# A change to a kernel

A Trainium2 kernel in raw Bass for eight cores. Each change is traced through the code before it is run; then its result is given, and at the end why.

## The inputs

From the reference program:

~~~python
D_MODEL = 1024
BATCH = 8
SEQ = 2048
DEPTH = 2
DEC_BATCH = 128
DEC_SEQ = 1
PAST_LEN = 8192
PAGE_SIZE = 128
N_A_LAYERS = DEPTH // 2
N_B_LAYERS = DEPTH - N_A_LAYERS
N_DENSE = (DEPTH + 1) // 2
N_MOE = DEPTH // 2
CONV_WIDTH = 31
CONV_CTX = CONV_WIDTH - 1
HEAD_DIM = 64
N_HEADS = D_MODEL // HEAD_DIM
N_KV_HEADS = 4
GROUP = N_HEADS // N_KV_HEADS
WINDOW = 128
BLOCK = WINDOW
D_FF = 2816
N_EXPERTS = 8
TOP_K = 2
D_EXPERT = 3584
PLE_DIM = 256
EPS = 1e-6
kernel_name = 'yoco_conformer_swa_sink_moe_decode_step'
def setup_inputs(seed: int = 0) -> dict:
    key = jax.random.key(seed)
    ks = iter(jax.random.split(key, 64))
    f32 = jnp.float32
    def nrm(shape, scale):
        return jax.random.normal(next(ks), shape, f32) * scale
    def gain(shape):
        return 1.0 + nrm(shape, 0.02)
    qd = N_HEADS * HEAD_DIM
    kvd = N_KV_HEADS * HEAD_DIM
    return {
        'x_prompt': nrm((BATCH, SEQ, D_MODEL), 1.0),
        'x_sample': nrm((DEC_BATCH, DEC_SEQ, D_MODEL), 1.0),
        'state_conv': nrm((N_A_LAYERS, DEC_BATCH, CONV_CTX, D_MODEL), 0.5),
        'cache_k': nrm((DEC_BATCH, WINDOW, N_KV_HEADS, HEAD_DIM), 1.0),
        'cache_v': nrm((DEC_BATCH, WINDOW, N_KV_HEADS, HEAD_DIM), 1.0),
        'p_prompt': nrm((DEPTH, BATCH, SEQ, PLE_DIM), 1.0),
        'p_sample': nrm((DEPTH, DEC_BATCH, DEC_SEQ, PLE_DIM), 1.0),
        'norm_mix': gain((DEPTH, D_MODEL)),
        'norm_ffn': gain((DEPTH, D_MODEL)),
        'norm_ple': gain((DEPTH, D_MODEL)),
        'conv_w_pw1': nrm((N_A_LAYERS, D_MODEL, 2 * D_MODEL), D_MODEL ** -0.5),
        'conv_b_pw1': nrm((N_A_LAYERS, 2 * D_MODEL), 0.02),
        'conv_w_dw': nrm((N_A_LAYERS, CONV_WIDTH, D_MODEL), CONV_WIDTH ** -0.5),
        'conv_b_dw': nrm((N_A_LAYERS, D_MODEL), 0.02),
        'conv_ln_g': gain((N_A_LAYERS, D_MODEL)),
        'conv_ln_b': nrm((N_A_LAYERS, D_MODEL), 0.02),
        'conv_w_pw2': nrm((N_A_LAYERS, D_MODEL, D_MODEL), D_MODEL ** -0.5),
        'conv_b_pw2': nrm((N_A_LAYERS, D_MODEL), 0.02),
        'norm_kv': gain((D_MODEL,)),
        'w_k': nrm((D_MODEL, kvd), D_MODEL ** -0.5),
        'w_v': nrm((D_MODEL, kvd), D_MODEL ** -0.5),
        'k_norm': gain((HEAD_DIM,)),
        'w_q': nrm((N_B_LAYERS, D_MODEL, qd), D_MODEL ** -0.5),
        'q_norm': gain((N_B_LAYERS, HEAD_DIM)),
        'sinks': nrm((N_B_LAYERS, N_HEADS), 0.5),
        'w_o': nrm((N_B_LAYERS, qd, D_MODEL), qd ** -0.5),
        'ffn_w_gate': nrm((N_DENSE, D_MODEL, D_FF), D_MODEL ** -0.5),
        'ffn_w_up': nrm((N_DENSE, D_MODEL, D_FF), D_MODEL ** -0.5),
        'ffn_w_down': nrm((N_DENSE, D_FF, D_MODEL), D_FF ** -0.5),
        'moe_w_router': nrm((N_MOE, D_MODEL, N_EXPERTS), D_MODEL ** -0.5),
        'moe_b_router': nrm((N_MOE, N_EXPERTS), 0.01),
        'moe_w_gate': nrm((N_MOE, N_EXPERTS, D_MODEL, D_EXPERT), D_MODEL ** -0.5),
        'moe_w_up': nrm((N_MOE, N_EXPERTS, D_MODEL, D_EXPERT), D_MODEL ** -0.5),
        'moe_w_down': nrm((N_MOE, N_EXPERTS, D_EXPERT, D_MODEL), D_EXPERT ** -0.5),
        'ple_w_gate': nrm((DEPTH, D_MODEL, D_MODEL), D_MODEL ** -0.5),
        'ple_w_proj': nrm((DEPTH, PLE_DIM, D_MODEL), PLE_DIM ** -0.5),
    }
~~~

## The kernel

This version passes the check below. Parts that the changes do not touch are left out, as marked.

~~~python
import numpy as np
import concourse.bass as bass
import concourse.mybir as mybir
from concourse.bass_utils import run_bass_kernel_spmd
F32 = mybir.dt.float32
BF16 = mybir.dt.bfloat16
AF = mybir.ActivationFunctionType
ALU = mybir.AluOpType
AX = mybir.AxisListType
NCORES = 8
D = 1024
SEQ = 2048
NS = 16
NT = SEQ + NS
TT = [(0, 512), (512, 512), (1024, 512), (1536, 512), (2048, NS)]
DFF = 2816
DEX = 3584
NEXP = 8
EPS = 1e-6
ATT_PIPE = 1
C_ID, C_ONESM, C_BLK, C_ONES, C_MC, C_MP, C_SEL4, C_SELE = 0, 128, 256, 384, 512, 1024, 1536, 1540
C_LT, C_I8 = 2564, 2692
NCONST = 2700
CAP = 640
ROWS = 17 * 128
def make_consts():
# ... lines 27 to 38 left out
    c[:, C_MC:C_MC + 512] = np.tile(mc, (1, 4))
    c[:, C_MP:C_MP + 512] = np.tile(mp, (1, 4))
# ... lines 41 to 49 left out
    def __init__(self, excl=False):
        self.w = None
        self.rs = {}
        self.excl = excl
class Sched:
    def __init__(self, nc, pre="sem_"):
        self.nc = nc
        self.pre = pre
        self.E = {"pe": nc.tensor, "act": nc.scalar, "dve": nc.vector, "pool": nc.gpsimd, "sp": nc.sync}
        self.semh = {}
        self.cnt = {}
        self.waited = {e: {} for e in self.E}
        for e in self.E:
            self.semh[e] = nc.alloc_semaphore(pre + e)
            self.cnt[e] = 0
    def _sem(self, key):
        if key not in self.semh:
            self.semh[key] = self.nc.alloc_semaphore(self.pre + key)
            self.cnt[key] = 0
    def wait(self, e, key, val):
        if val <= self.waited[e].get(key, 0):
            return
        self.E[e].wait_ge(self.semh[key], val)
        self.waited[e][key] = val
# ... lines 74 to 92 left out
    def mark(self, tok, r, w):
        k, v = tok
        for res in r:
            if v > res.rs.get(k, 0):
                res.rs[k] = v
        for res in w:
            res.w = tok
            res.rs = {}
    def op(self, e, fn, r=(), w=()):
        xr = [x for x in r if x.excl]
        if xr:
            r = [x for x in r if not x.excl]
            w = list(w) + xr
        self.deps(e, r, w)
        inst = fn(self.E[e])
        self.cnt[e] += 1
        inst.then_inc(self.semh[e], 1)
        self.mark((e, self.cnt[e]), r, w)
    def dma(self, q, out, in_, sem, r=(), w=()):
        self._sem(sem)
        self.deps(q, r, w)
        inst = self.E[q].dma_start(out=out, in_=in_)
        self.cnt[sem] += 16
        inst.then_inc(self.semh[sem], 16)
        self.mark((sem, self.cnt[sem]), r, w)
    def barrier(self, engines=("pe", "act", "dve", "pool", "sp")):
        for e in engines:
            for k in list(self.semh.keys()):
                if k == e:
                    continue
                self.wait(e, k, self.cnt[k])
    def finish(self):
        for k in list(self.semh.keys()):
            if k != "sp":
                self.wait("sp", k, self.cnt[k])
def build(stage=99, dbg=False):
    nc = bass.Bass("TRN2", target_bir_lowering=False)
    S = Sched(nc)
    def din(name, shape):
        return nc.dram_tensor(name, list(shape), F32, kind="ExternalInput").ap()
    def dout(name, shape):
        return nc.dram_tensor(name, list(shape), F32, kind="ExternalOutput").ap()
# ... lines 135 to 152 left out
    XG = nc.dram_tensor("xg_rows", [NEXP * ROWS, D], BF16).ap()
    YD = nc.dram_tensor("y_rows", [NEXP * ROWS, D], F32).ap()
    HD = nc.dram_tensor("h_rows", [NT, D], F32).ap()
    CNTD = nc.dram_tensor("cnt_row", [1, 9], mybir.dt.int32).ap()
    HALF = CAP // 2
    NB = CAP // 128
    ARENA = 212800
    arena = nc.alloc_sbuf_tensor("arena", [128, ARENA // 4], F32)
    def view(off, shape, dt=F32, p0=0):
        esz = 2 if dt == BF16 else 4
        n = 1
        for s_ in shape[1:]:
            n *= s_
        nb_ = n * esz
        assert off % 4 == 0 and nb_ % 4 == 0 and off + nb_ <= ARENA, (off, nb_)
        ap = arena[p0:p0 + shape[0], off // 4:(off + nb_) // 4]
        if dt != F32:
            ap = ap.bitcast(dt)
        if len(shape) == 3:
            ap = ap.rearrange("p (a b) -> p a b", a=shape[1])
        elif len(shape) == 4:
            ap = ap.rearrange("p (a b c) -> p a b c", a=shape[1], b=shape[2])
        return ap
    OFF_HT = 0
    OFF_XN = 66048
    OFF_C = 99072
    OFF_SQ = 111360
    OFF_TMP = 119552
    OFF_PH = 131840
# ... lines 182 to 186 left out
    def calloc(shape, dt=F32):
        esz = 4 if dt == F32 else 2
        n = 1
        for s_ in shape[1:]:
            n *= s_
        nb_ = ((n * esz + 31) // 32) * 32
        v = view(co[0], shape, dt)
        co[0] += nb_
        assert co[0] <= OFF_SQ
        return v
    ident = calloc([128, 128])
# ... lines 198 to 205 left out
    NPT = 106
    PT = calloc([128, NPT])
# ... lines 208 to 214 left out
    epsc = calloc([128, 1])
    halo = calloc([128, 8, 30])
    pcs = calloc([128, 8, 16])
    const_r = Res()
# ... lines 219 to 225 left out
    def ntmp():
        i = tmpi[0] % 6
        tmpi[0] += 1
        return i
    banks = [nc.alloc_psum_tensor("pb%d" % i, [128, 512], F32) for i in range(8)]
    b_r_ = [Res(excl=True) for _ in range(8)]
    bi = [0]
    reserved = set()
    def nb(hold=False):
        while True:
            i = bi[0] % 8
            bi[0] += 1
            if i not in reserved:
                break
        if hold:
            reserved.add(i)
        return i
    pho = [OFF_PH]
    def palloc(shape, dt=F32):
        esz = 4 if dt == F32 else 2
        n = 1
        for s_ in shape[1:]:
            n *= s_
        nb_ = ((n * esz + 31) // 32) * 32
        v = view(pho[0], shape, dt)
        pho[0] += nb_
        assert pho[0] <= ARENA, pho[0]
        return v
    def new_phase():
        S.barrier()
        pho[0] = OFF_PH
    P_NMIX = [0, 8]; P_NFFN = [16, 24]; P_NPLE = [32, 40]
    P_B1A, P_B1G, P_BDW, P_LNG, P_LNB, P_B2, P_NKV, P_QN, P_KN = 48, 56, 64, 72, 80, 88, 96, 104, 105
    def pcol(i):
        return PT[:, i:i + 1]
# ... lines 261 to 277 left out
    def rows(v):
        return v.rearrange("(c p) -> c p", p=128)
# ... lines 280 to 294 left out
        nr = (j1 - j0) * 8
# ... lines 296 to 308 left out
    def mmgroup(bk, ncols, pairs, r, prow=128):
        def fn(e):
            last = None
            for i, (l, rr) in enumerate(pairs):
                last = e.matmul(banks[bk][0:prow, 0:ncols], l, rr, start=(i == 0), stop=(i == len(pairs) - 1))
            return last
        S.op("pe", fn, r=list(r) + [b_r_[bk]][:0], w=[b_r_[bk]])
    def rsqrt(dst, src, r, wres, scale=1.0):
        S.op("act", lambda e: e.activation(out=dst, in_=src, func=AF.Sqrt, bias=epsc[0:dst.shape[0], 0:1], scale=scale), r=list(r) + [const_r], w=[wres])
        S.op("dve", lambda e: e.reciprocal(out=dst, in_=dst), w=[wres])
    def norm_tile(t, gbase, src=None):
        s0, n = TT[t]
        S.op("act", lambda e: e.activation(out=sq[:, :, 0:n], in_=hT[:, :, s0:s0 + n], func=AF.Square),
# ... lines 322 to 327 left out
        for c in range(8):
            S.op("dve", lambda e: e.scalar_tensor_tensor(out=xn[:, c, s0:s0 + n], in0=hT[:, c, s0:s0 + n], scalar=pcol(gbase + c),
                                                        in1=rs[:, 0:n], op0=ALU.mult, op1=ALU.mult),
                 r=[hT_r[c][t], tmp_r[ti], const_r], w=[xn_r[c][t]])
    def wload(dst, src, sem, res):
        S.dma("pool", dst, src, sem, w=[res])
    def kc_view(W):
        return W.rearrange("(c p) f -> p c f", p=128)
    def dump_dbg():
        S.barrier()
        S.dma("sp", dbg_o, arena[:, 0:8 * NT], "dbg")
        S.finish()
    xst = [palloc([128, D]), palloc([128, D])]
    xst_r = [Res(), Res()]
    for blk in range(17):
# ... lines 343 to 350 left out
        for half in range(2):
            bk = nb()
            def fn(e):
                last = None
                for j in range(4):
                    c = half * 4 + j
                    last = e.transpose(out=banks[bk][:, j * nr:(j + 1) * nr], in_=xst[i][0:nr, c * 128:(c + 1) * 128], identity=ident[0:nr, 0:nr])
                return last
# ... lines 359 to 470 left out
            def fdg(e):
                last = None
                for j in range(12):
                    last = e.activation(out=Dg[:, j, :], in_=identb, func=AF.Copy, scale=PTw[:, j, c:c + 1])
                return last
# ... lines 476 to 548 left out
    def swiglu_prep(first):
        sets = []
        for i in range(3):
            sets.append((palloc([128, 8, 256], BF16), palloc([128, 8, 256], BF16), palloc([128, 2, 1024], BF16), Res(), Res()))
        hact = [palloc([128, 2, NT], BF16), palloc([128, 2, NT], BF16)]
        for n_, (Wg, Wu, Wd, f0) in enumerate(first[:3]):
            sg_, su_, sd_, rgu, rd = sets[n_]
            wload(sg_, kc_view(Wg)[:, :, f0:f0 + 256], "wgu%d" % n_, rgu)
            wload(su_, kc_view(Wu)[:, :, f0:f0 + 256], "wgu%d" % n_, rgu)
            wload(sd_, Wd[f0:f0 + 256, :].rearrange("(c p) d -> p c d", p=128), "wd%d" % n_, rd)
        return sets, hact
    def swiglu_stream(blocks, gate_fn, prep):
        NSET = 3
        sets, hact = prep
        TT = [(0, 413), (413, 413), (826, 413), (1239, 413), (1652, 412)]
        hact_r = [[[Res() for _ in TT] for _ in range(2)] for _ in range(2)]
# ... lines 565 to 568 left out
        def load(n_):
            Wg, Wu, Wd, f0, _ = blocks[n_]
            sg_, su_, sd_, rgu, rd = sets[n_ % NSET]
            wload(sg_, kc_view(Wg)[:, :, f0:f0 + 256], "wgu%d" % (n_ % NSET), rgu)
            wload(su_, kc_view(Wu)[:, :, f0:f0 + 256], "wgu%d" % (n_ % NSET), rgu)
            wload(sd_, Wd[f0:f0 + 256, :].rearrange("(c p) d -> p c d", p=128), "wd%d" % (n_ % NSET), rd)
# ... lines 575 to 595 left out
        def down_group(n_, c, t):
            s0, n = TT[t]
            sg_, su_, sd_, rgu, rd = sets[n_ % NSET]
            hb = hact[n_ % 2]
            bk = nb()
            mmgroup(bk, n, [(sd_[:, fc, c * 128:(c + 1) * 128], hb[:, fc, s0:s0 + n]) for fc in range(2)],
                    r=[rd] + [hact_r[n_ % 2][fc][t] for fc in range(2)])
            S.op("dve", lambda e: e.tensor_tensor(out=hT[:, c, s0:s0 + n], in0=hT[:, c, s0:s0 + n], in1=banks[bk][:, 0:n], op=ALU.add),
                 r=[b_r_[bk]], w=[hT_r[c][t]])
# ... lines 605 to 644 left out
        pst = [palloc([128, 256]), palloc([128, 256])]
# ... lines 646 to 648 left out
        for blk in range(17):
# ... lines 650 to 657 left out
            def fn(e):
                last = None
                for j in range(2):
                    last = e.transpose(out=banks[bk][:, j * nr:(j + 1) * nr], in_=pst[i][0:nr, j * 128:(j + 1) * 128], identity=ident[0:nr, 0:nr])
                return last
# ... lines 663 to 714 left out
    def headnorm_a(bk, n):
        t1, t2 = ntmp(), ntmp()
        S.op("act", lambda e: e.copy(out=tmps[t1][:, 0:n], in_=banks[bk][:, 0:n]), r=[b_r_[bk]], w=[tmp_r[t1]])
        si_ = sqi[0] % 8
        sqi[0] += 1
        S.op("act", lambda e: e.activation(out=sq[:, si_, 0:n], in_=banks[bk][:, 0:n], func=AF.Square), r=[b_r_[bk], sq_r], w=[sqs_r[si_]])
        return (t1, t2, si_, n)
    def headnorm_b(st, dst, dst_r, gcol):
        t1, t2, si_, n = st
        b2 = nb()
        mmgroup(b2, n, [(blk64, sq[:, si_, 0:n])], r=[sqs_r[si_], const_r])
        rsqrt(tmps[t2][:, 0:n], banks[b2][:, 0:n], [b_r_[b2]], tmp_r[t2])
        S.op("dve", lambda e: e.scalar_tensor_tensor(out=dst, in0=tmps[t1][:, 0:n], scalar=gcol, in1=tmps[t2][:, 0:n], op0=ALU.mult, op1=ALU.mult),
             r=[tmp_r[t1], tmp_r[t2], const_r], w=dst_r)
# ... lines 729 to 742 left out
    for blk in range(17):
        c0 = blk * 128
        nr = 128 if blk < 16 else NS
# ... lines 746 to 761 left out
    for blk in (15, 16):
        c0 = blk * 128
        nr = 128 if blk < 16 else NS
# ... lines 765 to 776 left out
        src = tmps[t1][0:nr, :].rearrange("p (g u d) -> p g u d", g=4, u=2)[:, :, 0, :]
# ... lines 778 to 792 left out
        for cc in range(2):
# ... lines 794 to 810 left out
    def xalloc(shape, dt=F32):
        esz = 4 if dt == F32 else 2
        n_ = 1
        for s_ in shape[1:]:
            n_ *= s_
        nb_ = ((n_ * esz + 31) // 32) * 32
        v = view(xo[0], shape, dt)
        xo[0] += nb_
        assert xo[0] <= OFF_C
        return v
# ... lines 821 to 825 left out
    KAT = xalloc([128, 4, 4, 128], BF16)
# ... lines 827 to 829 left out
    PA = xalloc([128, 64], BF16)
    PB = xalloc([1, 64], BF16)
# ... lines 832 to 854 left out
    def fnk(e):
        last = None
        for g in range(4):
            last = e.transpose(out=banks[bk].bitcast(BF16)[:, g * NS:(g + 1) * NS], in_=K0s[0:NS, g * 128:(g + 1) * 128], identity=identb[0:NS, 0:NS])
        return last
# ... lines 860 to 864 left out
    def load_v0(sg):
        for si in range(4):
            S.dma("pool", V05[0:1, si, :, 0, :], cv[4 * sg + si, 0:1, :].rearrange("k (g d) -> k g d", d=64), "v0", w=[V0g_r])
        S.op("pool", lambda e: e.tensor_copy(out=V05[0:1, :, :, 1, :], in_=V05[0:1, :, :, 0, :]), w=[V0g_r])
# ... lines 869 to 879 left out
            def fn(e):
                last = None
                for hf in range(2):
                    e.matmul(banks[bSs[hf]][:, 0:256], identb, mk[:, 0:256], start=True, stop=False)
                for j in range(4):
                    c = 2 * g + j // 2
                    hf = j % 2
                    off = 64 * hf
                    jj = j // 2
                    last = e.matmul(banks[bSs[hf]][:, jj * 128:(jj + 1) * 128], kT[off:off + 64, g, kb * 128:(kb + 1) * 128],
                                    qT[off:off + 64, c, q0:q0 + 128], start=False, stop=(jj == 1))
                return last
# ... lines 892 to 902 left out
        def fn2(e):
            last = None
            for idx, (kb, pi) in enumerate(ps_):
                last = e.matmul(banks[bO][:, :], Vd[:, kb, g * 128:(g + 1) * 128], Pt[pi], start=(idx == 0), stop=(idx == len(ps_) - 1))
            return last
        S.op("pe", fn2, r=[Vd_r[kb] for kb, _ in ps_] + [P_r[pi] for _, pi in ps_], w=[b_r_[bO]])
        def fn3(e):
            last = None
            for idx, (kb, pi) in enumerate(ps_):
                last = e.matmul(banks[bD][:, :], ones_b, Pt[pi], start=(idx == 0), stop=(idx == len(ps_) - 1))
            return last
        S.op("pe", fn3, r=[P_r[pi] for _, pi in ps_] + [const_r], w=[b_r_[bD]])
        ti = ntmp()
        def fden(e):
            last = None
            for k in range(4):
                last = e.activation(out=tmps[ti][:, k * 128:(k + 1) * 128], in_=banks[bD][:, k * 128:(k + 1) * 128], func=AF.Identity,
                                    bias=esb2[:, 4 * g + k:4 * g + k + 1])
            return last
        S.op("act", fden, r=[b_r_[bD], const_r], w=[tmp_r[ti]])
        S.op("dve", lambda e: e.reciprocal(out=tmps[ti], in_=tmps[ti]), w=[tmp_r[ti]])
        for half in range(2):
# ... lines 925 to 946 left out
    for sg in range(4):
        KA, VA = KA2[sg % 2], VA2[sg % 2]
        KA_r, VA_r = KA2_r[sg % 2], VA2_r[sg % 2]
        KAr, VAr = KAr_r[sg % 2], VAr_r[sg % 2]
        for hb in range(2):
            bk = nb()
            def fnt(e):
                last = None
                for k in range(8):
                    idx = hb * 8 + k
                    si, g = idx // 4, idx % 4
                    last = e.transpose(out=banks[bk].bitcast(BF16)[:, k * 128:(k + 1) * 128], in_=KA[:, si, g * 128:(g + 1) * 128], identity=identb)
                return last
# ... lines 960 to 964 left out
        def fnsa(e):
            last = None
            for si in range(4):
                s_ = sg * 4 + si
                for h in range(16):
                    g = h // 4
                    c, hf = h // 2, h % 2
                    off = 64 * hf
                    col = si * 8 + c
                    last = e.matmul(banks[bSA[hf]][:, col:col + 1], KAT[off:off + 64, si, g, :], qT[off:off + 64, c, SEQ + s_:SEQ + s_ + 1], start=True, stop=True)
            return last
        S.op("pe", fnsa, r=[KAT_r] + [qT_r[c][16] for c in range(8)], w=[b_r_[bSA[0]], b_r_[bSA[1]]])
        def fnsb(e):
            last = None
            for si in range(4):
                s_ = sg * 4 + si
                for h in range(16):
                    g = h // 4
                    c, hf = h // 2, h % 2
                    off = 64 * hf
                    col = si * 8 + c
                    last = e.matmul(banks[bSB[hf]][0:1, col:col + 1], k0T[off:off + 64, g, s_:s_ + 1], qT[off:off + 64, c, SEQ + s_:SEQ + s_ + 1], start=True, stop=True)
            return last
# ... lines 988 to 996 left out
        def fno(e):
            last = None
            for si in range(4):
                for g in range(4):
                    col = si * 16 + 4 * g
                    e.matmul(banks[bO][:, col:col + 4], VA[:, si, g * 128:(g + 1) * 128], PA[:, col:col + 4], start=True, stop=False)
                    last = e.matmul(banks[bO][:, col:col + 4], V0g[0:1, si, g * 128:(g + 1) * 128], PB[0:1, col:col + 4], start=False, stop=True)
            return last
        S.op("pe", fno, r=[VA_r, VAr, V0g_r, PA_r, PB_r], w=[b_r_[bO]])
        def fnd(e):
            e.matmul(banks[bD][:, 0:64], ones_b, PA, start=True, stop=False)
            return e.matmul(banks[bD][:, 0:64], ones_b[0:1, :], PB[0:1, :], start=False, stop=True)
# ... lines 1009 to 1013 left out
        for half in range(2):
# ... lines 1015 to 1028 left out
    def overflow(cnti, cnt_r):
        if CAP >= NT:
            return
        NCH = (NT - CAP + 127) // 128
# ... lines 1033 to 1046 left out
        done = nc.alloc_semaphore("ov_done")
        go = {en: nc.alloc_semaphore("ov_go_" + en) for en in order if en != "sp"}
        def body(ei, row):
# ... lines 1050 to 1055 left out
            def fx(e):
                last = None
                for c in range(8):
                    last = e.transpose(out=banks[0].bitcast(BF16)[:, c * 128:(c + 1) * 128], in_=xo_[:, c * 128:(c + 1) * 128], identity=identb)
                return last
            S2.op("pe", fx, r=[xo_r], w=[pb_r[0]])
            S2.op("act", lambda e: e.copy(out=xoT, in_=banks[0].bitcast(BF16)[:, :].rearrange("p (c t) -> p c t", c=8)), r=[pb_r[0]], w=[xoT_r])
            for b_ in range(14):
# ... lines 1064 to 1067 left out
                for fc in range(2):
                    k0, k1 = 1 + 2 * fc, 2 + 2 * fc
                    def fg(e):
                        last = None
                        for bk, a_ in ((k0, 0), (k1, 1)):
                            for kc in range(8):
                                f0 = kc * 256 + fc * 128
                                last = e.matmul(banks[bk][:, 0:128], wgb[i][:, a_, f0:f0 + 128], xoT[:, kc, :], start=(kc == 0), stop=(kc == 7))
                        return last
                    S2.op("pe", fg, r=[xoT_r, wg_r[i]], w=[pb_r[k0], pb_r[k1]])
                    S2.op("act", lambda e: e.activation(out=so_, in_=banks[k0][:, 0:128], func=AF.Silu), r=[pb_r[k0]], w=[so_r])
                    S2.op("dve", lambda e: e.tensor_tensor(out=ho[:, b_ * 2 + fc, :], in0=so_, in1=banks[k1][:, 0:128], op=ALU.mult), r=[so_r, pb_r[k1]], w=[ho_r])
            for h_ in range(2):
# ... lines 1081 to 1086 left out
                def fd(e):
                    last = None
                    for fi in range(28):
                        last = e.matmul(banks[5 + h_][:, :], ho[:, fi, :], wdn[:, h_ * 28 + fi, :], start=(fi == 0), stop=(fi == 27))
                    return last
# ... lines 1092 to 1124 left out
    CT = [(b * 128, 128) for b in range(16)] + [(SEQ, NS)]
# ... lines 1126 to 1136 left out
    so = [205952]
    def salloc(shape, dt=F32):
        n_ = 1
        for s_ in shape[1:]:
            n_ *= s_
        v = view(so[0], shape, dt)
        so[0] += ((n_ * (2 if dt == BF16 else 4) + 31) // 32) * 32
        assert so[0] <= ARENA
        return v
    wr = salloc([128, 8, 8], BF16)
    ltb = salloc([128, 128], BF16)
    io8 = salloc([128, 8])
    lg = salloc([128, 17, 8])
    mx = salloc([128, 17, 8])
    ix = salloc([128, 17, 8], mybir.dt.uint32)
    ixf = salloc([128, 17, 2])
    oh1 = salloc([128, 17, 8])
    oh2 = salloc([128, 17, 8])
    selb = salloc([128, 17, 8], BF16)
    cum = salloc([128, 18, 8], BF16)
    rt1 = salloc([128, 4, 8])
    pos1 = salloc([128, 17])
    pos2 = salloc([128, 17])
    slot = [salloc([128, 17], mybir.dt.int32) for _ in range(2)]
    gw = [salloc([128, 17]) for _ in range(2)]
    ssq = salloc([128, 17])
    rsd = salloc([128, 17])
    ssq2 = salloc([128, 17])
    rsd2 = salloc([128, 17])
    cnt = salloc([128, 8])
    cnti = salloc([128, 9], mybir.dt.int32)
    wr_r, lt_r, lg_r, mx_r, ix_r, oh_r, sel_r, cum_r, rt_r, pos_r, cnt_r = [Res() for _ in range(11)]
    slot_r = [[Res() for _ in range(5)] for _ in range(2)]
    gw_r = [Res() for _ in range(5)]
    ssq_r = [Res() for _ in range(17)]
    rsd_r = [Res() for _ in range(17)]
    for i in range(2):
        wload(Wo[:, :, i * 512:(i + 1) * 512], kc_view(w_o)[:, :, i * 512:(i + 1) * 512], "wo", Wo_r)
# ... lines 1175 to 1185 left out
    def load_gu(n):
        e_, b_ = n // 14, n % 14
        i = n % 3
        S.dma("pool", gu[i].rearrange("p a c f -> p (a c f)").rearrange("p (a f) -> p a f", f=2048),
              moe_gu[e_, b_].rearrange("p (a f) -> p a f", f=2048), "gu%d" % i, w=[gu_r[i]])
    def load_wd(e_, h_, q_):
        src = moe_dn[e_, h_].rearrange("p (k f) -> p k f", f=512)[:, q_ * 7:(q_ + 1) * 7, :]
        S.dma("pool", Wd[h_][:, q_ * 7:(q_ + 1) * 7, :], src, "wdn%d%d" % (h_, q_), w=[Wd_r[h_][q_]] + (hT_all if e_ == 0 else []))
    for n in range(3):
        load_gu(n)
    lbank = [None]
    scat_r = []
    def wo_block(blk):
        c0, nr = CT[blk]
        i = blk % 2
        hres = [hT_r[c][blk // 4] for c in range(8)]
        for half in range(2):
            bT = nb()
            def fnt_(e):
                last = None
                for j in range(4):
                    last = e.transpose(out=banks[bT][0:nr, j * 128:(j + 1) * 128], in_=hT[:, half * 4 + j, c0:c0 + nr], identity=ident)
                return last
            S.op("pe", fnt_, r=hres + [const_r], w=[b_r_[bT]])
            bO = nb()
            def fno_(e):
                last = None
                for kc in range(8):
                    last = e.matmul(banks[bO][0:nr, :], qT[:, kc, c0:c0 + nr], Wo[:, kc, half * 512:(half + 1) * 512], start=(kc == 0), stop=(kc == 7))
                return last
            S.op("pe", fno_, r=[Wo_r] + [qT_r[c][blk] for c in range(8)], w=[b_r_[bO]])
            hs = slice(half * 512, half * 512 + 512)
            S.op("act", lambda e: e.copy(out=hst[i][0:nr, hs], in_=banks[bT][0:nr, :]), r=[b_r_[bT]], w=[hst_r[i]])
            S.op("dve", lambda e: e.tensor_tensor(out=hst[i][0:nr, hs], in0=hst[i][0:nr, hs], in1=banks[bO][0:nr, :], op=ALU.add),
                 r=[b_r_[bO]], w=[hst_r[i]])
        S.dma("sp", HD[c0:c0 + nr, :], hst[i][0:nr, :], "hst%d" % i, r=[hst_r[i]], w=[HD_r[blk]])
        S.op("act", lambda e: e.activation(out=xnt[blk][0:nr, :], in_=hst[i][0:nr, :], func=AF.Square, accum_out=ssq[0:nr, blk:blk + 1]),
             r=[hst_r[i]], w=[xnt_r[blk], ssq_r[blk]])
        S.op("act", lambda e: e.activation(out=rsd[0:nr, blk:blk + 1], in_=ssq[0:nr, blk:blk + 1], func=AF.Sqrt, bias=epsc[0:nr, 0:1], scale=1.0 / 1024.0),
             r=[ssq_r[blk], const_r], w=[rsd_r[blk]])
        S.op("dve", lambda e: e.reciprocal(out=rsd[0:nr, blk:blk + 1], in_=rsd[0:nr, blk:blk + 1]), w=[rsd_r[blk]])
        S.op("dve", lambda e: e.scalar_tensor_tensor(out=xnt[blk][0:nr, :], in0=hst[i][0:nr, :], scalar=rsd[0:nr, blk:blk + 1], in1=g2b[0:nr, :],
                                                     op0=ALU.mult, op1=ALU.mult), r=[hst_r[i], rsd_r[blk], g2b_r], w=[xnt_r[blk]])
    def logit_block(blk):
        c0, nr = CT[blk]
        i = blk % 2
        bX = nb()
        def fx(e):
            last = None
            for c in range(8):
                last = e.transpose(out=banks[bX].bitcast(BF16)[:, c * 128:c * 128 + nr], in_=xnt[blk][0:nr, c * 128:(c + 1) * 128], identity=identb[0:nr, 0:nr])
            return last
        S.op("pe", fx, r=[xnt_r[blk], const_r], w=[b_r_[bX]])
# ... lines 1239 to 1244 left out
        def fl(e):
            last = None
            for kc in range(8):
                last = e.matmul(banks[bL][0:nr, j * 8:(j + 1) * 8], xnTb[i][:, kc, 0:nr], wr[:, kc, :], start=(kc == 0), stop=(kc == 7))
            return last
        S.op("pe", fl, r=[xnTb_r[i], wr_r], w=[b_r_[bL]])
    def route_a(T):
        b0, k = 4 * T, (4 if T < 4 else 1)
        nr = 128 if T < 4 else NS
        bL = lbank[0]
        bs = slice(b0, b0 + k)
        S.op("dve", lambda e: e.tensor_tensor(out=lg[0:nr, bs, :], in0=banks[bL][0:nr, 0:8 * k].rearrange("p (b e) -> p b e", e=8),
                                              in1=brb[0:nr].unsqueeze(1).to_broadcast([nr, k, 8]), op=ALU.add), r=[b_r_[bL], const_r], w=[lg_r])
        reserved.discard(bL)
        for b in range(b0, b0 + k):
# ... lines 1260 to 1262 left out
        for q_, oh in ((0, oh1), (1, oh2)):
            S.op("dve", lambda e: e.tensor_tensor(out=oh[0:nr, bs, :], in0=io8[0:nr].unsqueeze(1).to_broadcast([nr, k, 8]),
                                                  in1=ixf[0:nr, bs, q_:q_ + 1].to_broadcast([nr, k, 8]), op=ALU.is_equal), r=[lt_r], w=[oh_r])
        S.op("dve", lambda e: e.tensor_tensor(out=selb[0:nr, bs, :], in0=oh1[0:nr, bs, :], in1=oh2[0:nr, bs, :], op=ALU.add), r=[oh_r], w=[sel_r])
        for b in range(b0, b0 + k):
            if b == 16:
                S.op("dve", lambda e: e.tensor_copy(out=cum[:, 17, :], in_=cum[:, 16, :]), w=[cum_r])
            S.op("dve", lambda e: e.tensor_tensor(out=cum[0:nr, b + 1, :], in0=cum[0:nr, b, :], in1=selb[0:nr, b, :], op=ALU.add), r=[sel_r], w=[cum_r])
        S.op("dve", lambda e: e.tensor_tensor(out=gw[1][0:nr, bs], in0=mx[0:nr, bs, 1], in1=mx[0:nr, bs, 0], op=ALU.subtract), r=[mx_r], w=[gw_r[T]])
        S.op("act", lambda e: e.activation(out=gw[1][0:nr, bs], in_=gw[1][0:nr, bs], func=AF.Exp), w=[gw_r[T]])
        S.op("dve", lambda e: e.tensor_scalar(out=gw[0][0:nr, bs], in0=gw[1][0:nr, bs], scalar1=1.0, scalar2=None, op0=ALU.add), w=[gw_r[T]])
        S.op("dve", lambda e: e.reciprocal(out=gw[0][0:nr, bs], in_=gw[0][0:nr, bs]), w=[gw_r[T]])
        S.op("dve", lambda e: e.tensor_tensor(out=gw[1][0:nr, bs], in0=gw[1][0:nr, bs], in1=gw[0][0:nr, bs], op=ALU.mult), w=[gw_r[T]])
    def route_b(T):
        b0, k = 4 * T, (4 if T < 4 else 1)
        nr = 128 if T < 4 else NS
        bs = slice(b0, b0 + k)
        bR = nb()
        def fr(e):
            last = None
            for j in range(k):
                e.matmul(banks[bR][0:nr, j * 8:(j + 1) * 8], ltb[0:nr, 0:nr], selb[0:nr, b0 + j, :], start=True, stop=False)
                last = e.matmul(banks[bR][0:nr, j * 8:(j + 1) * 8], ones_b[:, 0:nr], cum[:, b0 + j, :], start=False, stop=True)
            return last
        S.op("pe", fr, r=[lt_r, sel_r, cum_r, const_r], w=[b_r_[bR]])
        R3 = banks[bR][0:nr, 0:8 * k].rearrange("p (b e) -> p b e", e=8)
        for q_, (oh, ps) in enumerate(((oh1, pos1), (oh2, pos2))):
            S.op("dve", lambda e: e.tensor_tensor(out=rt1[0:nr, 0:k, :], in0=oh[0:nr, bs, :], in1=R3, op=ALU.mult), r=[oh_r, b_r_[bR]], w=[rt_r])
            S.op("dve", lambda e: e.tensor_reduce(out=ps[0:nr, bs], in_=rt1[0:nr, 0:k, :], axis=AX.X, op=ALU.add), r=[rt_r], w=[pos_r])
            S.op("dve", lambda e: e.scalar_tensor_tensor(out=slot[q_][0:nr, bs], in0=ixf[0:nr, bs, q_], scalar=float(ROWS), in1=ps[0:nr, bs],
                                                         op0=ALU.mult, op1=ALU.add), r=[oh_r, pos_r], w=[slot_r[q_][T]])
        for b in range(b0, b0 + k):
            for q_ in range(2):
# ... lines 1296 to 1304 left out
    for blk in range(17):
# ... lines 1306 to 1321 left out
    xgT = [view(111360 + i * 10240, [128, 8, 640], BF16)[:, :, 0:CAP] for i in range(2)]
    xgT_r = [Res() for _ in range(2)]
    hact = [view(131840 + i * 35840, [128, 28, 640], BF16)[:, :, 0:CAP] for i in range(2)]
    hact_r = [[Res() for _ in range(28)] for _ in range(2)]
    xst_ = [view(90624 + i * 2048, [128, D], BF16) for i in range(4)]
    xst_r_ = [Res() for _ in range(4)]
# ... lines 1328 to 1333 left out
    def load_x(e_, blk):
        i = xi_[0] % 4
        xi_[0] += 1
        r0 = e_ * ROWS + blk * 128
        S.dma("sp", xst_[i], XG[r0:r0 + 128, :], "xld%d" % i, r=scat_r + [xz_r], w=[xst_r_[i]])
        return i
    def tr_x(e_, blk, i):
        bX = nb()
        def fx(e):
            last = None
            for c in range(8):
                last = e.transpose(out=banks[bX].bitcast(BF16)[:, c * 128:(c + 1) * 128], in_=xst_[i][:, c * 128:(c + 1) * 128], identity=identb)
            return last
        S.op("pe", fx, r=[xst_r_[i], const_r], w=[b_r_[bX]])
        S.op("act", lambda e: e.copy(out=xgT[e_ % 2][:, :, blk * 128:(blk + 1) * 128], in_=banks[bX].bitcast(BF16)[:, :].rearrange("p (c t) -> p c t", c=8)),
             r=[b_r_[bX]], w=[xgT_r[e_ % 2]])
    def gu_unit(e_, b_, fc):
        n = e_ * 14 + b_
        i = n % 3
        X = xgT[e_ % 2]
        W = gu[i]
        fi = b_ * 2 + fc
        for hf in range(2):
            cs = slice(hf * HALF, (hf + 1) * HALF)
            bA, bB = nb(), nb()
            mmgroup(bA, HALF, [(W[:, 0, kc, fc * 128:(fc + 1) * 128], X[:, kc, cs]) for kc in range(8)], r=[gu_r[i], xgT_r[e_ % 2]])
            mmgroup(bB, HALF, [(W[:, 1, kc, fc * 128:(fc + 1) * 128], X[:, kc, cs]) for kc in range(8)], r=[gu_r[i], xgT_r[e_ % 2]])
            k = si_[0] % 3
            si_[0] += 1
            S.op("act", lambda e: e.activation(out=sil[k][:, 0:HALF], in_=banks[bA][:, 0:HALF], func=AF.Silu), r=[b_r_[bA]], w=[sil_r[k]])
            S.op("dve", lambda e: e.tensor_tensor(out=hact[e_ % 2][:, fi, cs], in0=sil[k][:, 0:HALF], in1=banks[bB][:, 0:HALF], op=ALU.mult),
                 r=[sil_r[k], b_r_[bB]], w=[hact_r[e_ % 2][fi]])
    def dn_group(e_, g):
        h_, blk = g // NB, g % NB
        bk = nb()
        mmgroup(bk, 512, [(hact[e_ % 2][:, fi, blk * 128:(blk + 1) * 128], Wd[h_][:, fi, :]) for fi in range(28)],
                r=hact_r[e_ % 2] + Wd_r[h_])
        k = yi[0] % 3
        yi[0] += 1
# ... lines 1373 to 1380 left out
    for blk in range(NB):
        tr_x(0, blk, load_x(0, blk))
    NG = 2 * NB
    for e_ in range(NEXP + 1):
        g = 0
        xl = []
        for b_ in range(14):
            if e_ == NEXP:
                break
            for fc in range(2):
                gu_unit(e_, b_, fc)
                u = b_ * 2 + fc + 1
                while e_ > 0 and g < (u * NG) // 28:
                    dn_group(e_ - 1, g)
                    g += 1
            n = e_ * 14 + b_
            if n + 3 < NEXP * 14:
                load_gu(n + 3)
            if e_ > 0 and 0 <= b_ < 4:
                load_wd(e_ - 1, 1, b_)
            if 8 <= b_ < 12:
                load_wd(e_, 0, b_ - 8)
            if e_ + 1 < NEXP:
                if 7 <= b_ < 7 + NB:
                    xl.append(load_x(e_ + 1, b_ - 7))
                if 8 <= b_ < 8 + NB:
                    tr_x(e_ + 1, b_ - 8, xl[b_ - 8])
        if e_ == NEXP:
            for q_ in range(4):
                load_wd(NEXP - 1, 1, q_)
            Wg = view(66048, [128, 8, 1024], BF16)
            Wp = view(82432, [128, 2, 1024], BF16)
            Wg_r, Wp_r = Res(), Res()
            for i in range(2):
                S.dma("pool", Wg[:, :, i * 512:(i + 1) * 512], kc_view(ple_g[1])[:, :, i * 512:(i + 1) * 512], "pleg%d" % i, w=[Wg_r] + gu_r)
            S.dma("pool", Wp, ple_p[1].rearrange("(c p) d -> p c d", p=128), "plep1", w=[Wp_r] + gu_r)
            while g < NG:
                dn_group(NEXP - 1, g)
                g += 1
    overflow(cnti, cnt_r)
    gpb = view(86528, [128, D])
    gpb_r = Res()
    S.dma("sp", gpb, norm_ple[1:2, :].to_broadcast([128, D]), "gpb", w=[gpb_r] + gu_r)
    fo = [111360]
    def falloc(shape, dt=F32):
        n_ = 1
        for s_ in shape[1:]:
            n_ *= s_
        v = view(fo[0], shape, dt)
        fo[0] += ((n_ * (2 if dt == BF16 else 4) + 31) // 32) * 32
        assert fo[0] <= 167680
        return v
    NC_ = 3
    hb = [falloc([128, D]) for _ in range(NC_)]
    y1 = [falloc([128, D]) for _ in range(NC_)]
    y2 = [falloc([128, D]) for _ in range(NC_)]
    xb = [falloc([128, D], BF16) for _ in range(2)]
    xTb = [falloc([128, 8, 128], BF16) for _ in range(2)]
    pst = [falloc([128, 256]) for _ in range(2)]
    pTb = [falloc([128, 2, 128], BF16) for _ in range(2)]
    sgb = [falloc([128, 512]) for _ in range(3)]
    hb_r, y1_r, y2_r = [[Res() for _ in range(NC_)] for _ in range(3)]
    xb_r, xTb_r, pst_r_, pTb_r = [[Res() for _ in range(2)] for _ in range(4)]
    sgb_r = [Res() for _ in range(3)]
    sgi = [0]
    fin_w = xgT_r + hact_r[0]
    def fetch_h(blk):
        c0, nr = CT[blk]
        i = blk % NC_
        S.dma("sp", hb[i][0:nr, :], HD[c0:c0 + nr, :], "fh%d" % i, r=[HD_r[blk]], w=[hb_r[i]] + (fin_w if blk < NC_ else []))
        j = blk % 2
        src = pp[1, c0:c0 + nr, :] if blk < 16 else psm[1, :, :]
        S.dma("sp", pst[j][0:nr, :], src, "fp%d" % j, w=[pst_r_[j]] + (fin_w if blk < 2 else []))
    def fetch_y(blk):
        c0, nr = CT[blk]
        i = blk % NC_
        T = blk // 4
        for q_, (yy, yr) in enumerate(((y1, y1_r), (y2, y2_r))):
            key = "fy%d%d" % (q_, i)
            S._sem(key)
            rr = [slot_r[q_][T], yz_r] + ywr
            ww = [yr[i]] + (fin_w if blk < NC_ else [])
            S.deps("pool", rr, ww)
            inst = nc.gpsimd.indirect_dma_start(out=yy[i][0:nr, :], out_offset=None, in_=YD[:, :],
                                                in_offset=bass.IndirectOffsetOnAxis(ap=slot[q_][0:nr, blk:blk + 1], axis=0))
            S.cnt[key] += 16
            inst.then_inc(S.semh[key], 16)
            S.mark((key, S.cnt[key]), rr, ww)
    def comb(blk):
        c0, nr = CT[blk]
        i, j = blk % NC_, blk % 2
        T = blk // 4
        for q_, (yy, yr) in enumerate(((y1, y1_r), (y2, y2_r))):
            S.op("dve", lambda e: e.scalar_tensor_tensor(out=hb[i][0:nr, :], in0=yy[i][0:nr, :], scalar=gw[q_][0:nr, blk:blk + 1], in1=hb[i][0:nr, :],
                                                         op0=ALU.mult, op1=ALU.add), r=[yr[i], gw_r[T]], w=[hb_r[i]])
        S.op("act", lambda e: e.activation(out=xb[j][0:nr, :], in_=hb[i][0:nr, :], func=AF.Square, accum_out=ssq2[0:nr, blk:blk + 1]),
             r=[hb_r[i]], w=[xb_r[j], ssq_r[blk]] + (fin_w if blk < 2 else []))
        S.op("act", lambda e: e.activation(out=rsd2[0:nr, blk:blk + 1], in_=ssq2[0:nr, blk:blk + 1], func=AF.Sqrt, bias=epsc[0:nr, 0:1], scale=1.0 / 1024.0),
             r=[ssq_r[blk], const_r], w=[rsd_r[blk]])
        S.op("dve", lambda e: e.reciprocal(out=rsd2[0:nr, blk:blk + 1], in_=rsd2[0:nr, blk:blk + 1]), w=[rsd_r[blk]])
        S.op("dve", lambda e: e.scalar_tensor_tensor(out=xb[j][0:nr, :], in0=hb[i][0:nr, :], scalar=rsd2[0:nr, blk:blk + 1], in1=gpb[0:nr, :],
                                                     op0=ALU.mult, op1=ALU.mult), r=[hb_r[i], rsd_r[blk], gpb_r], w=[xb_r[j]])
    def prep(blk):
        c0, nr = CT[blk]
        j = blk % 2
        bX, bP = nb(), nb()
        def fx(e):
            last = None
            for c in range(8):
                last = e.transpose(out=banks[bX].bitcast(BF16)[:, c * 128:c * 128 + nr], in_=xb[j][0:nr, c * 128:(c + 1) * 128], identity=identb[0:nr, 0:nr])
            return last
        def fp(e):
            last = None
            for c in range(2):
                last = e.transpose(out=banks[bP][:, c * 128:c * 128 + nr], in_=pst[j][0:nr, c * 128:(c + 1) * 128], identity=ident[0:nr, 0:nr])
            return last
        S.op("pe", fp, r=[pst_r_[j], const_r], w=[b_r_[bP]])
        S.op("act", lambda e: e.copy(out=pTb[j][:, :, 0:nr], in_=banks[bP][:, 0:256].rearrange("p (c t) -> p c t", c=2)[:, :, 0:nr]), r=[b_r_[bP]],
             w=[pTb_r[j]] + (fin_w if blk < 2 else []))
        S.op("pe", fx, r=[xb_r[j], const_r], w=[b_r_[bX]])
        S.op("act", lambda e: e.copy(out=xTb[j][:, :, 0:nr], in_=banks[bX].bitcast(BF16)[:, :].rearrange("p (c t) -> p c t", c=8)[:, :, 0:nr]),
             r=[b_r_[bX]], w=[xTb_r[j]] + (fin_w if blk < 2 else []))
    def ple_block(blk):
        c0, nr = CT[blk]
        i, j = blk % NC_, blk % 2
        for half in range(2):
            hs = slice(half * 512, half * 512 + 512)
            bA, bB = nb(), nb()
            def fa(e):
                last = None
                for kc in range(8):
                    last = e.matmul(banks[bA][0:nr, :], xTb[j][:, kc, 0:nr], Wg[:, kc, hs], start=(kc == 0), stop=(kc == 7))
                return last
            def fb(e):
                last = None
                for kc in range(2):
                    last = e.matmul(banks[bB][0:nr, :], pTb[j][:, kc, 0:nr], Wp[:, kc, hs], start=(kc == 0), stop=(kc == 1))
                return last
            S.op("pe", fb, r=[pTb_r[j], Wp_r], w=[b_r_[bB]])
            S.op("pe", fa, r=[xTb_r[j], Wg_r], w=[b_r_[bA]])
            k = sgi[0] % 3
            sgi[0] += 1
            S.op("act", lambda e: e.activation(out=sgb[k][0:nr, :], in_=banks[bA][0:nr, :], func=AF.Sigmoid), r=[b_r_[bA]],
                 w=[sgb_r[k]] + (fin_w if blk < 2 else []))
            S.op("dve", lambda e: e.tensor_tensor(out=sgb[k][0:nr, :], in0=sgb[k][0:nr, :], in1=banks[bB][0:nr, :], op=ALU.mult), r=[b_r_[bB]], w=[sgb_r[k]])
            S.op("pool", lambda e: e.tensor_tensor(out=hb[i][0:nr, hs], in0=hb[i][0:nr, hs], in1=sgb[k][0:nr, :], op=ALU.add), r=[sgb_r[k]], w=[hb_r[i]])
        dst = y[c0:c0 + nr, :] if blk < 16 else ys[:, :]
        S.dma("sp", dst, hb[i][0:nr, :], "fo%d" % i, r=[hb_r[i]])
    fetch_h(0)
    fetch_y(0)
    fetch_h(1)
    fetch_y(1)
    comb(0)
    prep(0)
    for blk in range(17):
        if blk + 2 < 17:
            fetch_h(blk + 2)
            fetch_y(blk + 2)
        if blk + 1 < 17:
            comb(blk + 1)
            prep(blk + 1)
        ple_block(blk)
    S.finish()
    return nc
def _core_inputs(inp, c):
    f = np.ascontiguousarray
    m = {
        "x": f(inp["x_prompt"][c]), "xs": f(inp["x_sample"][c * NS:(c + 1) * NS, 0]),
        "sc": f(inp["state_conv"][0, c * NS:(c + 1) * NS]),
        "ck": f(inp["cache_k"][c * NS:(c + 1) * NS].reshape(NS, 128, 256)),
        "cv": f(inp["cache_v"][c * NS:(c + 1) * NS].reshape(NS, 128, 256)),
        "pp": f(inp["p_prompt"][:, c]), "psm": f(inp["p_sample"][:, c * NS:(c + 1) * NS, 0]),
    }
    return m
def _shared_inputs(inp):
    f = lambda a: np.ascontiguousarray(np.asarray(a, dtype=np.float32))
    return {
        "norm_mix": f(inp["norm_mix"]), "norm_ffn": f(inp["norm_ffn"]), "norm_ple": f(inp["norm_ple"]),
        "w_pw1": f(inp["conv_w_pw1"][0]), "b_pw1": f(inp["conv_b_pw1"][0]), "w_dw": f(inp["conv_w_dw"][0]), "b_dw": f(inp["conv_b_dw"][0]),
        "ln_g": f(inp["conv_ln_g"][0]), "ln_b": f(inp["conv_ln_b"][0]), "w_pw2": f(inp["conv_w_pw2"][0]), "b_pw2": f(inp["conv_b_pw2"][0]),
        "norm_kv": f(inp["norm_kv"]), "w_k": f(inp["w_k"]), "w_v": f(inp["w_v"]), "k_norm": f(inp["k_norm"]).reshape(1, 64),
        "w_q": f(inp["w_q"][0]), "q_norm": f(inp["q_norm"]).reshape(1, 64), "sinks": f(inp["sinks"]).reshape(1, 16), "w_o": f(inp["w_o"][0]),
        "ffn_g": f(inp["ffn_w_gate"][0]), "ffn_u": f(inp["ffn_w_up"][0]), "ffn_d": f(inp["ffn_w_down"][0]),
        "w_r": f(inp["moe_w_router"][0]), "b_r": f(inp["moe_b_router"]).reshape(1, 8),
        "moe_gu": f(np.stack([np.asarray(inp["moe_w_gate"][0]).reshape(NEXP, 8, 128, 14, 256), np.asarray(inp["moe_w_up"][0]).reshape(NEXP, 8, 128, 14, 256)], 0)
                    .transpose(1, 4, 3, 0, 2, 5).reshape(NEXP, 14, 128, 4096)),
        "moe_dn": f(np.asarray(inp["moe_w_down"][0]).reshape(NEXP, 28, 128, 2, 512).transpose(0, 3, 2, 1, 4).reshape(NEXP, 2, 128, 28 * 512)),
        "ple_g": f(inp["ple_w_gate"]), "ple_p": f(inp["ple_w_proj"]),
        "consts": make_consts(),
    }
def kernel(**inputs):
    inp = {k: np.asarray(v) for k, v in inputs.items()}
    nc = build()
    shared = _shared_inputs(inp)
    in_maps = []
    for c in range(NCORES):
        m = dict(shared)
        m.update(_core_inputs(inp, c))
        in_maps.append(m)
    res = run_bass_kernel_spmd(nc, in_maps, core_ids=list(range(NCORES)))
    R = res.results
# ... lines 1582 to 1591 left out
~~~

## The check

Each version is built for the chip and then run in the instruction-level simulator with its race detector on. The run must end, and the outputs must be finite and agree with the reference within bounds. A version can fail by a data race, a semaphore race, a deadlock, NaN or inf, wrong values, a read of memory that it has not written, or a refusal by the build. The simulator fills memory that was never written with NaN and refuses most reads of bytes that still belong to an earlier tile. The race detector takes semaphore waits and drains, with what follows from them, as order. Queue order serves between TensorE's matmuls and transposes, except in the row-tile case below; on another engine it does not order a compute instruction's write after an earlier compute instruction's read, whatever the distance. It also counts as data races, when nothing orders them, two engines on one PSUM bank and 32-partition quadrant, reads included; two matmuls from different row tiles of one tiling mode into one bank and quadrant; and two Pool instructions in which different Q7 cores both read or both write the same 16 partitions, the cores being counted from each operand's start partition. A wait on an engine's compute instruction covers its earlier compute instructions. Most reads of SBUF or PSUM bytes last written under another tensor's name are refused, padding included.

## Change 1, to the kernel above

~~~diff
--- before.py
+++ after.py
@@ -1421,6 +1421,7 @@
     gpb = view(86528, [128, D])
     gpb_r = Res()
     S.dma("sp", gpb, norm_ple[1:2, :].to_broadcast([128, D]), "gpb", w=[gpb_r] + gu_r)
+    S.op("act", lambda e: e.activation(out=gpb, in_=gpb, func=AF.Copy, scale=32.0), w=[gpb_r])
     fo = [111360]
     def falloc(shape, dt=F32):
         n_ = 1
@@ -1428,9 +1429,9 @@
             n_ *= s_
         v = view(fo[0], shape, dt)
         fo[0] += ((n_ * (2 if dt == BF16 else 4) + 31) // 32) * 32
-        assert fo[0] <= 167680
+        assert fo[0] <= 203520
         return v
-    NC_ = 3
+    NC_ = 5
     hb = [falloc([128, D]) for _ in range(NC_)]
     y1 = [falloc([128, D]) for _ in range(NC_)]
     y2 = [falloc([128, D]) for _ in range(NC_)]
@@ -1438,12 +1439,12 @@
     xTb = [falloc([128, 8, 128], BF16) for _ in range(2)]
     pst = [falloc([128, 256]) for _ in range(2)]
     pTb = [falloc([128, 2, 128], BF16) for _ in range(2)]
-    sgb = [falloc([128, 512]) for _ in range(3)]
+    sgb = [falloc([128, 512]) for _ in range(4)]
     hb_r, y1_r, y2_r = [[Res() for _ in range(NC_)] for _ in range(3)]
     xb_r, xTb_r, pst_r_, pTb_r = [[Res() for _ in range(2)] for _ in range(4)]
-    sgb_r = [Res() for _ in range(3)]
+    sgb_r = [Res() for _ in range(4)]
     sgi = [0]
-    fin_w = xgT_r + hact_r[0]
+    fin_w = xgT_r + hact_r[0] + hact_r[1]
     def fetch_h(blk):
         c0, nr = CT[blk]
         i = blk % NC_
@@ -1466,7 +1467,7 @@
             S.cnt[key] += 16
             inst.then_inc(S.semh[key], 16)
             S.mark((key, S.cnt[key]), rr, ww)
-    def comb(blk):
+    def comb_a(blk):
         c0, nr = CT[blk]
         i, j = blk % NC_, blk % 2
         T = blk // 4
@@ -1475,9 +1476,11 @@
                                                          op0=ALU.mult, op1=ALU.add), r=[yr[i], gw_r[T]], w=[hb_r[i]])
         S.op("act", lambda e: e.activation(out=xb[j][0:nr, :], in_=hb[i][0:nr, :], func=AF.Square, accum_out=ssq2[0:nr, blk:blk + 1]),
              r=[hb_r[i]], w=[xb_r[j], ssq_r[blk]] + (fin_w if blk < 2 else []))
-        S.op("act", lambda e: e.activation(out=rsd2[0:nr, blk:blk + 1], in_=ssq2[0:nr, blk:blk + 1], func=AF.Sqrt, bias=epsc[0:nr, 0:1], scale=1.0 / 1024.0),
-             r=[ssq_r[blk], const_r], w=[rsd_r[blk]])
-        S.op("dve", lambda e: e.reciprocal(out=rsd2[0:nr, blk:blk + 1], in_=rsd2[0:nr, blk:blk + 1]), w=[rsd_r[blk]])
+    def comb_b(blk):
+        c0, nr = CT[blk]
+        i, j = blk % NC_, blk % 2
+        S.op("pool", lambda e: e.tensor_scalar(out=rsd2[0:nr, blk:blk + 1], in0=ssq2[0:nr, blk:blk + 1], scalar1=1024.0 * EPS, scalar2=-0.5,
+                                               op0=ALU.add, op1=ALU.pow), r=[ssq_r[blk]], w=[rsd_r[blk]])
         S.op("dve", lambda e: e.scalar_tensor_tensor(out=xb[j][0:nr, :], in0=hb[i][0:nr, :], scalar=rsd2[0:nr, blk:blk + 1], in1=gpb[0:nr, :],
                                                      op0=ALU.mult, op1=ALU.mult), r=[hb_r[i], rsd_r[blk], gpb_r], w=[xb_r[j]])
     def prep(blk):
@@ -1500,9 +1503,10 @@
         S.op("pe", fx, r=[xb_r[j], const_r], w=[b_r_[bX]])
         S.op("act", lambda e: e.copy(out=xTb[j][:, :, 0:nr], in_=banks[bX].bitcast(BF16)[:, :].rearrange("p (c t) -> p c t", c=8)[:, :, 0:nr]),
              r=[b_r_[bX]], w=[xTb_r[j]] + (fin_w if blk < 2 else []))
-    def ple_block(blk):
+    plb = {}
+    def ple_mm(blk):
         c0, nr = CT[blk]
-        i, j = blk % NC_, blk % 2
+        j = blk % 2
         for half in range(2):
             hs = slice(half * 512, half * 512 + 512)
             bA, bB = nb(), nb()
@@ -1518,28 +1522,39 @@
                 return last
             S.op("pe", fb, r=[pTb_r[j], Wp_r], w=[b_r_[bB]])
             S.op("pe", fa, r=[xTb_r[j], Wg_r], w=[b_r_[bA]])
-            k = sgi[0] % 3
+            k = sgi[0] % 4
             sgi[0] += 1
             S.op("act", lambda e: e.activation(out=sgb[k][0:nr, :], in_=banks[bA][0:nr, :], func=AF.Sigmoid), r=[b_r_[bA]],
                  w=[sgb_r[k]] + (fin_w if blk < 2 else []))
+            plb[half] = (bB, k)
+    def ple_out(blk):
+        c0, nr = CT[blk]
+        i = blk % NC_
+        for half in range(2):
+            hs = slice(half * 512, half * 512 + 512)
+            bB, k = plb[half]
             S.op("dve", lambda e: e.tensor_tensor(out=sgb[k][0:nr, :], in0=sgb[k][0:nr, :], in1=banks[bB][0:nr, :], op=ALU.mult), r=[b_r_[bB]], w=[sgb_r[k]])
-            S.op("pool", lambda e: e.tensor_tensor(out=hb[i][0:nr, hs], in0=hb[i][0:nr, hs], in1=sgb[k][0:nr, :], op=ALU.add), r=[sgb_r[k]], w=[hb_r[i]])
+            S.op("dve", lambda e: e.tensor_tensor(out=hb[i][0:nr, hs], in0=hb[i][0:nr, hs], in1=sgb[k][0:nr, :], op=ALU.add), r=[sgb_r[k]], w=[hb_r[i]])
         dst = y[c0:c0 + nr, :] if blk < 16 else ys[:, :]
         S.dma("sp", dst, hb[i][0:nr, :], "fo%d" % i, r=[hb_r[i]])
-    fetch_h(0)
-    fetch_y(0)
-    fetch_h(1)
-    fetch_y(1)
-    comb(0)
+    for blk in range(3):
+        fetch_h(blk)
+        fetch_y(blk)
+    comb_a(0)
+    comb_b(0)
+    comb_a(1)
     prep(0)
     for blk in range(17):
+        if blk + 3 < 17:
+            fetch_h(blk + 3)
+            fetch_y(blk + 3)
+        ple_mm(blk)
+        if blk + 1 < 17:
+            comb_b(blk + 1)
+            prep(blk + 1)
         if blk + 2 < 17:
-            fetch_h(blk + 2)
-            fetch_y(blk + 2)
-        if blk + 1 < 17:
-            comb(blk + 1)
-            prep(blk + 1)
-        ple_block(blk)
+            comb_a(blk + 2)
+        ple_out(blk)
     S.finish()
     return nc
 def _core_inputs(inp, c):
~~~

### Trace

1. The diff, hunk by hunk.
- `gpb` gets an in-place ScalarE Copy with scale 32.0, recorded on `gpb_r`.
- The `falloc` limit goes from 167680 to 203520. `NC_` goes from 3 to 5, so `hb`, `y1` and `y2` have five slots each, with semaphores `fh0..4`, `fy00..14` and `fo0..4`.
- `sgb` and `sgb_r` go from 3 to 4. `fin_w` gains `hact_r[1]`. `xb`, `xTb`, `pst` and `pTb` stay at two slots.
- `comb` splits into `comb_a` (DVE combine, ACT Square with sum) and `comb_b` (Pool add and pow into `rsd2`, then the DVE product into `xb[j]`). ACT Sqrt and DVE reciprocal go.
- `ple_block` splits into `ple_mm` (matmuls, Sigmoid, `plb[half]`) and `ple_out` (DVE multiply, DVE add into `hb`, store). The add moves from Pool to DVE.
- The prologue fetches blocks 0, 1, 2 and the loop fetches `blk + 3`. `comb_a` runs two blocks ahead, `comb_b` and `prep` one ahead.

2. `gpb` scaling. The DMA writes 86528 to 90624 with `w=[gpb_r] + gu_r`. The Copy has `w=[gpb_r]`, so its recorded predecessor is the DMA token, and the product in `comb_b` has `gpb_r` in its reads. The body of `deps` is left out; the printed `mark` supplies the token. Both operands are F32 in SBUF with equal shape, legal for ScalarE. Writer, scaler and reader form a chain through `gpb_r`.

3. Does the new scale match the formula? The old factor is 1/sqrt(ssq/1024 + EPS). The new one is (ssq + 1024·EPS)^-0.5 times 32, and sqrt(1024) = 32, so they are equal. For the Pool op, input and output are `[nr,1]` F32 in SBUF, with no PSUM operand. Whether Pool takes `ALU.pow` the Trainium skill does not say; no printed line refuses it. `ssq2` is written by the Square under `ssq_r[blk]` and read with that resource; `rsd2` goes to DVE through `rsd_r[blk]`. For block 16, both touch rows 0 to 15 only. The arithmetic closes; legality of pow keeps a small residue.

4. Space. `hb`, `y1` and `y2`: 15 × 4096 = 61440. `xb`: 4096, `xTb`: 4096, `pst`: 2048, `pTb`: 1024, `sgb`: 4 × 2048 = 8192. The sum is 80896, and 111360 + 80896 = 192256, below 203520. The `salloc` area begins at 205952. The assertion holds.

5. Does the growth run over live data? `hact[1]` covers 167680 to 203520 and is read by `dn_group(7, ...)`. Those groups' reads are `hact_r[e_ % 2] + Wd_r[h_]`, and `fin_w` now lists `hact_r[1]`. Each first use has it: `hb`, `y1` and `y2` for blk below `NC_` = 5, `pst`, `xb`, `xTb` and `pTb` for blk below 2. `sgb` takes k = 0, 1 at block 0 and k = 2, 3 at block 1, both below 2, so all four slots are covered. Overwriting the writer tokens in `fin_w` keeps a chain, since each later writer depends on the previous one. The added `+ hact_r[1]` closes this; `overflow`'s buffers are partly left out and precede all of it.

6. PSUM. Starting at offset 0, `ple_mm(0)` takes four banks, offsets 0 to 3, with `bB` at 1 and 3. `prep(1)` takes 4 and 5. `ple_out(0)` then reads 1 and 3. `ple_mm(1)` takes 6, 7, 0, 1. The reader of bank 1 is issued before it is rewritten and is recorded under `b_r_[bB]`, which is `excl`. `plb` is rewritten by `ple_mm(1)` only after `ple_out(0)`. In a middle trip six banks are again drawn between `ple_mm` and `ple_out`, fewer than eight. No bank in use is retaken.

7. `hb` rotation. At trip 2, `fetch_h(5)` writes slot 0; `ple_out(0)` issued its store `fo0` at trip 0, reading `hb_r[0]`. Live blocks at trip 2 are 2, 3, 4, 5: slots 2, 3, 4, 0. Distinct. The DVE add in `ple_out` writes `hb_r[i]` and reads `sgb_r[k]`, and the store reads `hb_r[i]`. The five slots suffice.

8. `xb` rotation. Trip 0 issues `comb_b(1)` and `prep(1)` on slot 1, then `comb_a(2)` on slot 0, whose last reader, the transpose of `prep(0)`, was issued in the prologue. A middle trip 7: `comb_b(8)` and `prep(8)` on slot 0, `comb_a(9)` on slot 1, last read by `prep(7)` at trip 6. Last trip 16 does neither. The Square's scratch output is overwritten by `comb_b` before `prep` reads it. `xTb` and `pTb`: `prep(1)` writes slot 1 while `ple_mm(0)` used slot 0. These two-slot buffers hold.

9. `pst` rotation. Is two slots still enough with fetches three ahead? The line is `j = blk % 2` with `S.dma("sp", pst[j][0:nr, :], src, "fp%d" % j, w=[pst_r_[j]] + ...)`. The prologue:
- `fetch_h(0)`: `pst[0]` gets block 0, `fp0` total 16.
- `fetch_h(1)`: `pst[1]` gets block 1, `fp1` total 16.
- `fetch_h(2)`: `pst[0]` gets block 2, `fp0` total 32.
Only then comes `prep(0)`, whose `fp` transposes `pst[j][0:nr, c * 128:(c + 1) * 128]` with j = 0 and `r=[pst_r_[j], const_r]`. The recorded writer is (`fp0`, 32), so the transpose is ordered after block 2's data. Block 0's rows of `pp[1]` are gone before anyone read them.

10. The loop repeats this. Trip 0: `fetch_h(3)` writes `pst[1]` before `prep(1)` reads `pst[1]`, so block 1 gets block 3's rows. Middle trip 7: `fetch_h(10)` writes `pst[0]`, then `prep(8)` reads it as block 8. Trip 13: `fetch_h(16)` overwrites rows 0 to 15 of `pst[0]`, then `prep(14)` reads 128 rows. Trips 14 and 15 fetch nothing; `prep(15)` and `prep(16)` read the right rows. So blocks 0 to 14 take wrong per-layer embedding rows, block 14 only in its first 16.

11. How does it show? Write-after-write and read-after-write are recorded through `pst_r_[j]`, so it is an ordered loss, not a race. All bytes are written and finite. The values enter `pTb`, then `bB`, then `sgb` times `bB`, added into `hb` and stored to `y`. `p_prompt` is independent unit normal per token, projected with a `PLE_DIM ** -0.5` scale, so the wrong term is about unit size times a sigmoid. Such an error is of the output's own order.

12. Engine neighbours: with Sqrt removed, its waits pass to the Pool op through `ssq_r`, and `comb_b`'s DVE product reads `rsd_r`. Each wait refers to an instruction issued earlier in program order, so no cycle forms.

13. Weighing: the pow on Pool is a slight uncertainty for the build. The `pst` overwrite is certain on every schedule and gives finite, well ordered, wrong results for nearly all prompt tokens. The forecast is a value mismatch.

Verdict before the run: it gives wrong values (chance of passing: 3 in 100).

### Result

The version was refused by the build.

~~~text
AssertionError: tensor_scalar on nc.gpsimd: op0=add and op1=pow must each be one of bypass, add, subtract, mult, max, min, is_equal, is_gt, is_ge, is_le, is_lt, the Pool engine's TENSOR_SCALAR op set (neuron-cc: NCC_IXCG966 "Instruction engine check failed (Pool)"; a bit-vector op pair is a Vector-engine-only form there, NCC_IBIR766). not_equal and the bit-vector ops run on nc.vector.tensor_scalar; divide, pow, mod and abs_max on neither engine's tensor_scalar
  line 1544, in build: comb_b(0)
  line 1482, in comb_b: S.op("pool", lambda e: e.tensor_scalar(out=rsd2[0:nr, blk:blk + 1], in0=ssq2[0:nr, blk:blk + 1], scalar1=1024.0 * EPS, scalar2=-0.5,
  line 107, in op: inst = fn(self.E[e])
  line 1482, in <lambda>: S.op("pool", lambda e: e.tensor_scalar(out=rsd2[0:nr, blk:blk + 1], in0=ssq2[0:nr, blk:blk + 1], scalar1=1024.0 * EPS, scalar2=-0.5,
~~~

## Why change 1 failed

Another version passed the same check. Against the failing version (the hunks that bear on the fault; 3 others are left out):

~~~diff
--- before.py
+++ after.py
@@ -1421,6 +1421,8 @@
     gpb = view(86528, [128, D])
     gpb_r = Res()
     S.dma("sp", gpb, norm_ple[1:2, :].to_broadcast([128, D]), "gpb", w=[gpb_r] + gu_r)
+    mhalf = salloc([128, 1])
+    S.op("pool", lambda e: e.memset(mhalf, -0.5), w=[gpb_r])
     S.op("act", lambda e: e.activation(out=gpb, in_=gpb, func=AF.Copy, scale=32.0), w=[gpb_r])
     fo = [111360]
     def falloc(shape, dt=F32):
@@ -1479,8 +1482,9 @@
     def comb_b(blk):
         c0, nr = CT[blk]
         i, j = blk % NC_, blk % 2
-        S.op("pool", lambda e: e.tensor_scalar(out=rsd2[0:nr, blk:blk + 1], in0=ssq2[0:nr, blk:blk + 1], scalar1=1024.0 * EPS, scalar2=-0.5,
-                                               op0=ALU.add, op1=ALU.pow), r=[ssq_r[blk]], w=[rsd_r[blk]])
+        S.op("pool", lambda e: e.tensor_scalar(out=rsd2[0:nr, blk:blk + 1], in0=ssq2[0:nr, blk:blk + 1], scalar1=1024.0 * EPS, scalar2=None,
+                                               op0=ALU.add), r=[ssq_r[blk]], w=[rsd_r[blk]])
+        S.op("pool", lambda e: e.tensor_tensor(out=rsd2[0:nr, blk:blk + 1], in0=rsd2[0:nr, blk:blk + 1], in1=mhalf[0:nr, :], op=ALU.pow), w=[rsd_r[blk]])
         S.op("dve", lambda e: e.scalar_tensor_tensor(out=xb[j][0:nr, :], in0=hb[i][0:nr, :], scalar=rsd2[0:nr, blk:blk + 1], in1=gpb[0:nr, :],
                                                      op0=ALU.mult, op1=ALU.mult), r=[hb_r[i], rsd_r[blk], gpb_r], w=[xb_r[j]])
     def prep(blk):
~~~

The message names the call and the rule: on `nc.gpsimd`, both ops of a `tensor_scalar` must come from bypass, add, subtract, mult, max, min and five comparisons. That rule comes from the message. `comb_b` issues `S.op("pool", lambda e: e.tensor_scalar(..., scalar1=1024.0 * EPS, scalar2=-0.5, op0=ALU.add, op1=ALU.pow)`. `add` is in the set and `pow` is not.

`Sched.op` runs `inst = fn(self.E[e])` while the program is being built, so the first call, the prologue's `comb_b(0)`, raises the error. The message adds that `pow` is on neither engine's `tensor_scalar`, so naming "dve" there would be refused too.

The repair splits the operation. Pool `tensor_scalar` keeps only `op0=ALU.add` with `scalar2=None`. A Pool `tensor_tensor` then applies `ALU.pow` with `in1=mhalf[0:nr, :]`, and `mhalf` is a new `[128, 1]` tile filled with -0.5 by a Pool `memset`. The forbidden form is gone and the value is the same, (ssq + 1024·EPS) to the power -0.5. This is a cure for the refusal, not a way to silence it. That `tensor_tensor` admits `pow` is shown by the pass alone.

On a chip. The build refuses this version, so no program exists and nothing reaches a chip.

The trace in hindsight. Step 3 went wrong. It stood on the deciding operand, wrote "Whether Pool takes `ALU.pow` the Trainium skill does not say; no printed line refuses it", and closed legality as "a small residue". An open question was taken as near-permission. The printed code gave a warning: every other printed `tensor_scalar` and `scalar_tensor_tensor` uses only `ALU.add` or `ALU.mult`, and the removed lines took the root with a ScalarE Sqrt and a DVE reciprocal. `ALU.pow` appears nowhere in the printed code before the change. Step 13 then ranked a run-time fault above a build check, although a refusal comes before any value exists.

The `pst` fault of steps 9 and 10 follows from the printed lines: `fetch_h(2)` refills `pst[0]` before `prep(0)` reads it, and blocks 0 to 14 are affected. Its effect on the outputs was not run. The printed hunks of the passing version do not touch `pst`; whether one of the 3 left out cures it is not shown. The byte total 80896 in step 4 and the bank count in step 6 recount correctly.

To carry over. When a change gives an instruction an ALU op that the kernel has not used before, as `ALU.pow` in a Pool `tensor_scalar` here, treat its legality for that instruction form and engine as an open build risk, and weigh it ahead of any run-time fault.
